# A change to a kernel

A Trainium2 kernel in raw Bass for eight cores. Each change is traced through the code before it is run; then its result is given, and at the end why.

## The inputs

From the reference program:

~~~python
D_MODEL = 2048
BATCH = 16
SEQ = 256
DEPTH = 1
DEC_BATCH = 4
DEC_SEQ = 2048
PAST_LEN = 256
GRID_W = 64
ATT_HEAD_DIM = 64
V_HEAD_DIM = 2 * ATT_HEAD_DIM
ATT_WIDTH = D_MODEL // 2
N_ATT_HEADS = ATT_WIDTH // V_HEAD_DIM
QK_WIDTH = N_ATT_HEADS * 2 * ATT_HEAD_DIM
SGU_WIDTH = D_MODEL // 2
SGU_GROUP_DIM = 128
N_SGU_GROUPS = SGU_WIDTH // SGU_GROUP_DIM
CHUNK = 128
MIX_WIDTH = ATT_WIDTH + SGU_WIDTH
IN_WIDTH = 2 * QK_WIDTH + ATT_WIDTH + 2 * SGU_WIDTH
D_FF = 4 * D_MODEL
Q_BLOCK = 128
ROPE_BASE = 10000.0
EPS = 1e-6
kernel_name = "hybrid_diffattn_sgu_dit_step"
def setup_inputs(seed: int = 0) -> dict:
    key = jax.random.key(seed)
    ks = jax.random.split(key, 24)
    f32 = jnp.float32
    nrm = lambda k, s, sc: jax.random.normal(k, s, f32) * sc
    L, D = DEPTH, D_MODEL
    return {
        "x_prompt": nrm(ks[0], (BATCH, SEQ, D), 1.0),
        "x_sample": nrm(ks[1], (DEC_BATCH, DEC_SEQ, D), 1.0),
        "cache_k": nrm(ks[2], (DEC_BATCH, L, PAST_LEN, N_ATT_HEADS, 2, ATT_HEAD_DIM), 1.0),
        "cache_v": nrm(ks[3], (DEC_BATCH, L, PAST_LEN, N_ATT_HEADS, V_HEAD_DIM), 1.0),
        "c": nrm(ks[4], (DEC_BATCH, D), 1.0),
        "c_ctx": nrm(ks[5], (D,), 1.0),
        "w_ada": nrm(ks[6], (L, D, 6 * D), 0.5 * D ** -0.5),
        "b_ada": nrm(ks[7], (L, 6 * D), 0.02),
        "norm1_w": 1.0 + nrm(ks[8], (L, D), 0.02),
        "norm2_w": 1.0 + nrm(ks[9], (L, D), 0.02),
        "w_in": nrm(ks[10], (L, D, IN_WIDTH), D ** -0.5),
        "q_norm_w": 1.0 + nrm(ks[11], (L, ATT_HEAD_DIM), 0.02),
        "k_norm_w": 1.0 + nrm(ks[12], (L, ATT_HEAD_DIM), 0.02),
        "lambda_q1": nrm(ks[13], (L, ATT_HEAD_DIM), 0.1),
        "lambda_k1": nrm(ks[14], (L, ATT_HEAD_DIM), 0.1),
        "lambda_q2": nrm(ks[15], (L, ATT_HEAD_DIM), 0.1),
        "lambda_k2": nrm(ks[16], (L, ATT_HEAD_DIM), 0.1),
        "subln_w": 1.0 + nrm(ks[17], (L, V_HEAD_DIM), 0.02),
        "sgu_norm_w": 1.0 + nrm(ks[18], (L, SGU_WIDTH), 0.02),
        "w_s": nrm(ks[19], (L, N_SGU_GROUPS, CHUNK, CHUNK), CHUNK ** -0.5),
        "b_s": 1.0 + nrm(ks[20], (L, N_SGU_GROUPS, CHUNK), 0.01),
        "w_o": nrm(ks[21], (L, MIX_WIDTH, D), MIX_WIDTH ** -0.5),
        "w_ff1": nrm(ks[22], (L, D, D_FF), D ** -0.5),
        "w_ff2": nrm(ks[23], (L, D_FF, D), D_FF ** -0.5),
    }
~~~

## The kernel

This version passes the check below. Parts that the changes do not touch are left out, as marked.

~~~python
import heapq
import math
from collections import deque
import numpy as np
import concourse.bass as bass
import concourse.mybir as mybir
from concourse.bass_utils import run_bass_kernel_spmd
F32 = mybir.dt.float32
BF16 = mybir.dt.bfloat16
AF = mybir.ActivationFunctionType
ALU = mybir.AluOpType
AX = mybir.AxisListType
D = 2048
# ... lines 14 to 17 left out
K = 1024
SB = 16512
# ... lines 20 to 30 left out
LAT = {"pe": 330.0, "act": 200.0, "dve": 150.0, "pool": 200.0}
class Node:
    __slots__ = ("eng", "dma", "sem", "val", "snap")
class Ev:
    __slots__ = ("done", "cbs")
    def __init__(self):
        self.done = False
        self.cbs = []
    def then(self, f):
        if self.done:
            f()
        else:
            self.cbs.append(f)
    def fire(self):
        self.done = True
        cbs, self.cbs = self.cbs, []
        for f in cbs:
            f()
class Pool:
    def __init__(self, S, items=()):
        self.S = S
# ... lines 52 to 54 left out
    def give(self, x):
        for r in self.want:
            if r[0] == "fix" and x in r[2]:
                r[2].discard(x)
                if not r[2]:
                    self.want.remove(r)
                    self.S.wake(r[3], None)
                return
        self.free.append(x)
        self.serve()
# ... lines 65 to 90 left out
class Sched:
    def __init__(self, nc):
        self.nc = nc
        self.eng = {"pe": nc.tensor, "act": nc.scalar, "dve": nc.vector, "pool": nc.gpsimd, "sp": nc.sync}
# ... lines 95 to 103 left out
        self.bank = [dict() for _ in range(8)]
# ... lines 105 to 110 left out
        self.seq = 0
# ... lines 112 to 121 left out
    def sbuf(self, name, shape, dt, off):
        h = self.nc.alloc_sbuf_tensor_at(name, list(shape), dt, offset=off)
        a = h[:]
        size = 2 if dt == BF16 else 4
        row = int(np.prod(shape[1:]))
        assert off % 32 == 0 and off + row * size <= SBEND, (name, off)
        self.tens[a.tensor.name] = ("s", off, row, size)
        return a
# ... lines 130 to 140 left out
        key = (ap.tensor.name, ap.offset, ap.ap)
# ... lines 142 to 162 left out
    def add(self, eng, fn, reads=(), writes=(), key=None, dr=(), dw=()):
        dma = key is not None
        deps = set()
        sr, sw, banks = [], [], set()
# ... lines 167 to 209 left out
        if dma and key in self.dlast:
# ... lines 211 to 231 left out
        wl = list(waits.items())
# ... lines 233 to 241 left out
        nd.eng = eng
# ... lines 243 to 279 left out
    def post(self, eng, cost, emit, lat, mode=None, nbytes=0, prio=None):
        ev = Ev()
        self.seq += 1
        heapq.heappush(self.q[eng], (self.prio if prio is None else prio, self.seq, ev, cost, emit, lat, mode, nbytes))
        self.backlog[eng] += cost
        self.at(0, lambda: self.dispatch(eng))
        return ev
# ... lines 287 to 289 left out
        _, _, ev, cost, emit, lat, mode, nbytes = heapq.heappop(self.q[eng])
# ... lines 291 to 335 left out
    def spawn(self, gen, prio):
        th = Thread()
        th.gen, th.prio, th.end = gen, prio, Ev()
        self.live += 1
        self.wake(th, None)
        return th.end
# ... lines 342 to 371 left out
            def one():
                n[0] -= 1
                if n[0] == 0:
                    self.wake(th, None)
# ... lines 376 to 384 left out
    def pick(self, costs):
        return min(costs, key=lambda e: max(self.until[e], self.now) + self.backlog[e] + costs[e])
    def is_ps(self, ap):
        return self.tens[ap.tensor.name][0] == "p"
    def mm(self, ops, mode="full", cost=None, prio=None):
        def fn(e):
            for o, l, r, st, sp in ops:
                ins = e.matmul(o, lhsT=l, rhs=r, start=st, stop=sp, skip_group_check=True)
            return ins
        if cost is None:
            cost = sum(count(o[2]) / 2.4 + 2.5 for o in ops) * 1.01
        return self.post("pe", cost, lambda: self.add("pe", fn, reads=[x for o in ops for x in (o[1], o[2])],
                                                      writes=[o[0] for o in ops]), LAT["pe"], mode=mode, prio=prio)
    def tr(self, ops, ident):
        def fn(e):
            for o, i in ops:
                ins = e.transpose(o, i, ident)
            return ins
        return self.post("pe", 57.0 * len(ops), lambda: self.add("pe", fn, reads=[o[1] for o in ops] + [ident],
                                                                 writes=[o[0] for o in ops]), LAT["pe"], mode="full")
    def cact(self, n, aps=0, accum=False):
        return (170 if n > 64 else 205) + 0.833 * n + 93 * aps + (190 if accum else 0)
    def cdve(self, aps, n, two=False, scal=0, accum=False):
# ... lines 408 to 416 left out
    def act(self, out, in_, func, bias=0.0, scale=1.0, accum=None):
        rd = [in_] + [x for x in (bias, scale) if not isinstance(x, float)]
        kw = {} if accum is None else {"accum_out": accum}
        return self.post("act", self.cact(count(in_), len(rd) - 1, accum is not None), lambda: self.add(
            "act", lambda e: e.activation(out=out, in_=in_, func=func, bias=bias, scale=scale, **kw),
            reads=rd, writes=[out] + ([accum] if accum is not None else [])), LAT["act"])
    def acts(self, ops, cost, table=()):
# ... lines 424 to 434 left out
    def tt(self, out, a, b, op, eng="dve"):
        if eng == "any":
            eng = self.pick({"dve": self.cdve((out, a, b), count(a), two=True), "pool": 150 + 2.5 * count(a)})
        cost = self.cdve((out, a, b), count(a), two=True) if eng == "dve" else 150 + 2.5 * count(a)
        return self.post(eng, cost, lambda: self.add(eng, lambda e: e.tensor_tensor(out=out, in0=a, in1=b, op=op),
                                                     reads=[a, b], writes=[out]), LAT[eng])
    def ts(self, out, a, s1, s2, op0, op1=ALU.bypass):
        rd = [a] + [x for x in (s1, s2) if x is not None and not isinstance(x, float)]
        kw = {} if s2 is None else {"op1": op1}
        return self.post("dve", self.cdve((out, a), count(a), scal=len(rd) - 1), lambda: self.add(
            "dve", lambda e: e.tensor_scalar(out=out, in0=a, scalar1=s1, scalar2=s2, op0=op0, **kw), reads=rd, writes=[out]), LAT["dve"])
    def affine(self, out, a, scale, bias):
        n = count(a)
        e = self.pick({"act": self.cact(n, 2 if bias is not None and scale is not None else 1), "dve": self.cdve((out, a), n, scal=2)})
        if scale is None:
            if e == "act":
                return self.act(out, a, AF.Identity, bias=bias)
            return self.ts(out, a, bias, None, ALU.add)
        if e == "act":
            if bias is None:
                return self.act(out, a, AF.Copy, scale=scale)
            return self.act(out, a, AF.Identity, bias=bias, scale=scale)
# ... lines 457 to 462 stand in the diff
        return self.post("dve", (140 + count(a)) / 0.96 + (85 if accum is not None else 0), lambda: self.add(
            "dve", lambda e: e.scalar_tensor_tensor(out=out, in0=a, scalar=s, in1=b, op0=op0, op1=op1, **kw),
            reads=rd, writes=[out] + ([accum] if accum is not None else [])), LAT["dve"])
    def copy(self, out, a, eng="any"):
        if eng == "any":
            eng = self.pick({"act": self.cact(count(a)), "dve": self.cdve((out, a), count(a))})
        if eng == "act":
            return self.act(out, a, AF.Copy)
        return self.post("dve", self.cdve((out, a), count(a)), lambda: self.add(
            "dve", lambda e: e.tensor_copy(out=out, in_=a), reads=[a], writes=[out]), LAT["dve"])
# ... lines 473 to 479 left out
    def load(self, out, src, key, cast=False, dr=(), prio=None, parts=1):
        if parts > 1:
# ... lines 482 to 484 left out
            def one():
                left[0] -= 1
                if not left[0]:
                    ev.fire()
# ... lines 489 to 491 left out
        eng = "pool" if cast else "sp"
# ... lines 493 to 495 left out
    def store(self, dst, in_, key, dw=(), prio=None, rows=128):
        nb = rows * count(in_) * (2 if in_.dtype == BF16 else 4)
        return self.post("sp", 450.0, lambda: self.add(
            "sp", lambda e: e.dma_start(out=dst, in_=in_), reads=[in_], key=key, dw=dw), 0, nbytes=nb, prio=prio)
    def turn(self, out, in_, key, sbuf_src=True, dr=(), prio=None):
        n = count(out)
        return self.post("sp", 300.0 + 1.7 * n, lambda: self.add(
            "sp", lambda e: e.dma_start_transpose(out=out, in_=in_), reads=[in_] if sbuf_src else [], writes=[out], key=key, dr=dr),
            0, nbytes=n * 256 * 2, prio=prio)
# ... lines 505 to 509 left out
def count(ap):
    return int(np.prod([n for _, n in ap.ap[1:]]))
def bview(ap, dims):
    return bass.AP(ap.tensor, ap.offset, [list(ap.ap[0])] + [list(d) for d in dims])
def flat(ap):
    n = len(ap.shape)
    if n == 2:
        return ap
    names = "abcd"[:n - 1]
    return ap.rearrange("p %s -> p (%s)" % (" ".join(names), " ".join(names)))
def build_program():
    nc = bass.Bass("TRN2", target_bir_lowering=False)
    def din(name, shape):
        return nc.dram_tensor(name, list(shape), F32, kind="ExternalInput").ap()
    def dout(name, shape):
        return nc.dram_tensor(name, list(shape), F32, kind="ExternalOutput").ap()
# ... lines 526 to 528 left out
    wa0 = din("wa0", [8, 128, 8192]); wa1 = din("wa1", [32, 128, 4096])
    bcol = din("bcol", [128, 4, 16, 2]); brow = din("brow", [16, 16, 32])
    nwc = din("nwc", [128, 2, 16, 2])
    wqkv = din("wqkv", [12, 128, 4096])
    wg = din("wg", [4, 128, 4096]); wu = din("wu", [8, 128, 2048]); wo = din("wo", [4, 128, 8192])
    wf1 = din("wf1", [32, 128, 4096]); wf2 = din("wf2", [32, 128, 4096])
    qkw = din("qkw", [128, 4, 64]); lamv = din("lamv", [128, 4, 64])
    sublnw = din("sublnw", [128, 128]); sgunw = din("sgunw", [128, 8])
# ... lines 537 to 544 left out
    def xrows(tt):
        return xp[tt * 128:(tt + 1) * 128, :] if tt < 4 else xs[(tt - 4) * 128:(tt - 3) * 128, :]
    def yrows(tt):
        return yp[tt * 128:(tt + 1) * 128, :] if tt < 4 else ys[(tt - 4) * 128:(tt - 3) * 128, :]
    S = Sched(nc)
    PS = S.psum("ps")
    PSB = PS.bitcast(BF16)
    banks = Pool(S, range(8))
    def bank(j):
        return PS[:, j * 512:(j + 1) * 512]
    def bank16(j):
        return PSB[:, j * 1024:(j + 1) * 1024]
# ... lines 557 to 562 left out
    identb = const("identb", [128, 128], BF16)
    scT = const("scT", [128, 16, 32], BF16)
    A1 = const("A1", [128, 16, 2]); S1 = const("S1", [128, 16, 2])
    A2 = const("A2", [128, 16, 2]); S2 = const("S2", [128, 16, 2])
    nw_t = const("nw_t", [128, 2, 16, 2]); bcol_t = const("bcol_t", [128, 4, 16, 2])
    sel_t = const("sel_t", [128, 2]); subw = const("subw", [128, 128]); sgw = const("sgw", [128, 8])
    qkw_t = const("qkw_t", [128, 4, 64])
    neglam = const("neglam", [128, 1]); epsc = const("epsc", [128, 1])
    gp = const("gp", [16, 4, 32])
    gsts = Pool(S, [const("gst%d" % i, [16, 32]) for i in range(2)])
    brs = [const("br%d" % i, [16, 32]) for i in range(2)]
    stats = Pool(S, [const("st%d" % i, [128, 8]) for i in range(24)])
    modc = const("modc", [128, 4, 2])
    assert o[0] <= 6 * K, o[0]
    cosq = S.sbuf("cosq", [128, 8, 64], BF16, SB + 6 * K); sinq = S.sbuf("sinq", [128, 8, 64], BF16, SB + 7 * K)
# ... lines 578 to 588 stand in the diff
    KT, QT, VV = [], [], []
    for i in range(2):
        b = b0 + i * SLOT
        KT.append(S.sbuf("KT%d" % i, [128, 22, 2, 128], BF16, b))
        QT.append(S.sbuf("QT%d" % i, [128, 12, 2, 128], BF16, b + 11264))
        VV.append(S.sbuf("VV%d" % i, [128, 22, 2, 130], BF16, b + 11264 + 6144))
    slot1 = b0 + SLOT
    z1 = b0 + 2 * SLOT
    p1 = z1 + 16 * K
    sqs = Pool(S, [S.sbuf("sq%d" % i, [128, 512], F32, z1 + i * 2048) for i in range(2)])
    t1s = Pool(S, [S.sbuf("t1", [128, 512], F32, z1 + 4096)])
    t2s = Pool(S, [S.sbuf("t2", [128, 512], F32, z1 + 6144)])
    t3s = Pool(S, [S.sbuf("t3", [128, 512], F32, SB + 12 * K)])
    kr = [S.sbuf("kr%d" % i, [128, 512], BF16, z1 + 8192 + i * 1024) for i in range(8)]
    krs = Pool(S, range(8))
    Pt = [S.sbuf("P%d" % i, [128, 2, 1024], BF16, p1 + i * 4096) for i in range(3)]
    Ps = Pool(S)
    modl = S.sbuf("modl", [128, 256], F32, p1 + 12 * K)
# ... lines 607 to 623 stand in the diff
    def link(op, ev):
        op.then(ev.fire)
# ... lines 626 to 660 stand in the diff
        a = S.memset(scT, 0.0)
        yield S.act(cE_t, cT_t, AF.Exp, scale=-1.0)
        yield S.act(cE_t, cE_t, AF.Ln, bias=1.0)
# ... lines 664 to 686 stand in the diff
        yield ops + [ld]
        yield [S.tt(dst.rearrange("p t (h d) -> p t h d", h=2), bview(tab[:, 0, 0:1], ((32, n), (0, 2), (1, 32))),
                    bview(qkw_t[:, w, 0:1], ((0, n), (32, 2), (1, 32))), ALU.mult) for dst, n, w in ((cosk, 16, 2), (cosq, 8, 0))]
        yield S.load(tab, rsin, "tab", cast=False)
        for dst, n, w in ((sink, 16, 3), (sinq, 8, 1)):
            for hf in range(2):
                done.append(S.stt(dst[:, :, hf * 32:hf * 32 + 32], tab[:, 0:n, :], 2.0 * hf - 1.0,
                                  qkw_t[:, w:w + 1, hf * 32:hf * 32 + 32].to_broadcast([128, n, 32]), ALU.mult, ALU.mult))
        done.append(S.ts(subw, subw, 1.0 - LAM_INIT, None, ALU.mult))
        yield [S.tt(lam_p[:, j, :], lam_t[:, 2 * j, :], lam_t[:, 2 * j + 1, :], ALU.mult) for j in range(2)]
        st = yield stats
        yield S.red(st[:, 0:2], lam_p)
        yield S.act(st[:, 2:4], st[:, 0:2], AF.Exp)
        yield S.tt(neglam, st[:, 3:4], st[:, 2:3], ALU.subtract)
        yield S.ts(neglam, neglam, -LAM_INIT, None, ALU.add)
# ... lines 702 to 709 stand in the diff
        yield S.mm([(b[:, i * 2:i * 2 + 2], mod[:, i * 128:(i + 1) * 128], sel_t, i == 0, i == m - 1) for i in range(m)],
                   mode="f32", cost=110.0 * m)
        src = b[:, 0:2 * m].rearrange("p (k r) -> p k r", r=2)
        bc = bcol_t[:, 2 * which + ch, k0:k0 + m, :]
        A, B = (A1, S1) if which == 0 else (A2, S2)
        if ch == 0:
            yield S.tt(B[:, k0:k0 + m, :], src, bc, ALU.add)
        else:
            yield S.tt(modc[:, 0:m, :], src, bc, ALU.add)
            yield S.stt(A[:, k0:k0 + m, :], modc[:, 0:m, :], 1.0, nw_t[:, which, k0:k0 + m, :], ALU.add, ALU.mult)
    def ada0():
        yield [sc_ev, const_ev]
        for u in range(8):
# ... lines 723 to 731 stand in the diff
            if u % 2 == 1:
                mod_ev[u // 2].fire()
# ... lines 734 to 745 stand in the diff
    def early_tile(tt):
        yield [xnev[tt], ident_ev]
        src = xn[xnbuf[tt]]
        last = []
        for q in range(2):
            j = yield banks
            yield S.tr([(bank16(j)[:, i * 128:(i + 1) * 128], src[:, (q * 8 + i) * 128:(q * 8 + i + 1) * 128]) for i in range(8)], identb)
            c = S.copy(hT[:, q * 8:q * 8 + 8, tt * 128:(tt + 1) * 128], bank16(j).rearrange("p (k t) -> p k t", k=8))
            c.then(lambda j=j: banks.give(j))
            last.append(c)
# ... lines 756 to 790 stand in the diff
    QTev = [evs(6) for _ in range(4)]
    VVev = [evs(11) for _ in range(4)]
    proj_end, att_end, sc_end, av_done = evs(4), evs(5), evs(5), evs(5)
    outs = [t2s] + [t3s] * 3
    chains = {p: [] for p in range(4)}
    for e in (att_end, sc_end, av_done):
        e[4].fire()
    def chain_qk(b, kind, t0, p, op):
# ... lines 799 to 815 stand in the diff
        yield S.red(st, g8(sq))
# ... lines 817 to 831 stand in the diff
                    ops.append(S.tt(bview(kf[:, hf * 16:hf * 16 + 1], ((64, 8), (32, 2), (1, 16))),
# ... lines 833 to 856 stand in the diff
        ct, sn = (cosq, sinq) if kind == "q" else (cosk, sink)
        ops = [S.tt(bview(t1, ((256, 2), (64, 4), (1, 64))), bview(zn, ((256, 2), (64, 4), (1, 64))),
                    bview(ct[:, ti, :], ((64, 2), (0, 4), (1, 64))), ALU.mult, eng="any" if PO else "dve")]
        d3 = ((256, 2), (64, 4), (1, 32))
        for hf in range(2):
# ... lines 862 to 872 stand in the diff
        s = p % 2
        yield [op, att_end[p - 2 if p >= 2 else 4]]
        dst = VV[s][:, t0:t0 + 2, :, 0:128]
        v4 = lambda a: a.rearrange("p (t h d) -> p t h d", t=2, h=2)
        sv_rows = sv[t0 * 128:(t0 + 2) * 128, p * 256:(p + 1) * 256].rearrange("(t p) n -> p t n", p=128) if t0 < 4 else None
        if t0 < 4:
            vf = yield outs[p]
            yield S.copy(vf, bank(b))
            banks.give(b)
            yield S.copy(dst, v4(vf))
        else:
            yield S.copy(dst, v4(bank(b)))
            banks.give(b)
        VVev[p][t0 // 2].fire()
        if t0 < 4:
            S.store(sv_rows, vf.rearrange("p (t n) -> p t n", t=2), "sk").then(lambda: S.at(STORE_SLACK if p else 0.0, lambda: outs[p].give(vf)))
# ... lines 889 to 894 stand in the diff
                              "cv%d" % t, cast=True))
        kj = yield krs
        ops.append(S.load(kr[kj].rearrange("p (t n) -> p t n", t=2), ck[:, p * 256:(p + 1) * 256].rearrange("(t p) n -> p t n", p=128),
                          "ck", cast=True))
        yield ops
        VVev[p][10].fire()
        yield S.turn(KT[s][:, 20:22].rearrange("p t h n -> p (t h) n"), kr[kj], "kr%d" % kj)
        krs.give(kj)
        KTev[p][10].fire()
    def spawn_chain(b, kind, t0, p, op):
        g = chain_v(b, t0, p, op) if kind == "v" else chain_qk(b, kind, t0, p, op)
        chains[p].append(S.spawn(g, CH if p == 0 else 22))
    def proj_bank(W, kind, t0, p):
        b = yield banks
        for i in range(2):
            for k0 in range(0, 16, 4):
                op = S.mm([(bank(b)[:, i * 256:(i + 1) * 256], hts(kc, t0 + i), W[:, kc, :], kc == 0, kc == 15) for kc in range(k0, k0 + 4)])
# ... lines 912 to 967 stand in the diff
    ada_end, ada_mm_end = Ev(), Ev()
    def ada1():
        def row_sums(c, u, stores):
            yield stores
            yield gtok
            b = brs[u % 2]
            yield [S.load(b, brow[:, c * 8 + u, :], "br%d" % (u % 2)), S.load(gp, bass.AP(gpart.tensor, (c * 8 + u) * 2048, [[32, 16], [512, 4], [1, 32]]), "gp", dr=[("gp", c, u, r) for r in range(2)])]
            yield ROW_SLACK
            gst = yield gsts
            yield S.red(gst, bview(gp, ((1, 32), (32, 4))))
# ... lines 978 to 984 left out
        def tiles(i0, i1, w, name, m):
            nxt = S.load(flat(w), wa1[i0], name, cast=True, parts=4)
            for i in range(i0, i1):
# ... lines 988 to 991 left out
                j = yield banks
                yield ada_mm(w, bank(j), 256)
                if i < i1 - 1:
                    nxt = S.load(flat(w), wa1[i + 1], name, cast=True, parts=4)
                yield S.copy(m, bank(j)[:, 0:256])
                if chunk < 2:
                    yield from ada_cols(m, bank(j), 256, chunk, u * 2, 1)
                    banks.give(j)
                else:
                    banks.give(j)
# ... lines 1002 to 1008 stand in the diff
        ada_end.fire()
        yield wo_end
        yield h2raw
        yield from tiles(24, 32, g2w, "g2w", modf)
        yield ends
        link(gate_load(1, g2_t), g2_ev)
    att_ev = [evs(8) for _ in range(6)]
    Stok, Otok = Pool(S, [0]), Pool(S, [0])
    O = [bank(4), bank(5)]
    def finalize(h, q0, op):
        yield op
        st = yield stats
# ... lines 1021 to 1034 left out
        t0 = q0 // 128
# ... lines 1036 to 1039 left out
    def attention(p):
# ... lines 1041 to 1047 left out
        items = []
# ... lines 1049 to 1101 left out
            def one():
                left[0] -= 1
                if left[0] == 0:
                    Stok.give(0)
# ... lines 1106 to 1159 left out
        for n, (nb, t0) in enumerate(GORD):
# ... lines 1161 to 1182 left out
        ops = [S.load(flat(bs_t), bsb, "bsb")]
# ... lines 1184 to 1280 left out
        for tt in range(12):
# ... lines 1282 to 1287 left out
        for tt in range(12):
# ... lines 1289 to 1304 left out
        for tt in range(12):
# ... lines 1306 to 1331 left out
        st = yield stats
        sto = link(S.store(x1d[tt], xw[b], "x1d%d" % b, dw=[("x1", tt)]), x1_ev[tt])
        yield S.act(xm[j], xw[b], AF.Square, accum=st[:, 0:1])
# ... lines 1335 to 1375 left out
    def ff():
# ... lines 1377 to 1410 left out
        for rd in range(8):
            if rd == 0:
                seq = [(j, f, tb) for j in (0, 1) for f in range(2) for tb in (0, 1)] + [(j, f, 2) for j in (0, 1) for f in range(2)]
                seq += [(j, f, tb) for j in (2, 3) for f in range(2) for tb in range(3)]
            else:
                seq = [(j, f, tb) for j in range(4) for f in range(2) for tb in range(3)]
            last = {u[0]: i for i, u in enumerate(seq)}
            a_ev = {}
            for i, (j, f, tb) in enumerate(seq):
                k = ("1", rd, j)
                yield [wf_ev[k]] + ([h2_ev[tb]] if rd == 0 else [])
                W = wf_t[wfbuf[k]].rearrange("p (k n) -> p k n", k=16)
# ... lines 1423 to 1427 left out
                if last[j] == i:
                    op.then(lent[k].fire if k in lent else lambda k=k: wfs.give(wfbuf[k]))
            for nb in range(4):
                k = ("2", rd, nb)
                yield wf_ev[k]
                W = wf_t[wfbuf[k]].rearrange("p (k n) -> p k n", k=8)
                for tt in range(12):
                    if nb == 0 and tt % 4 == 0:
                        yield [a_ev[fc, tt // 4] for fc in range(8)]
                    b = yield banks
                    op = S.mm([(bank(b), aT[:, fc, tt * 128:(tt + 1) * 128], W[:, fc, :], fc == 0, fc == 7) for fc in range(8)])
# ... lines 1439 to 1457 stand in the diff
    for p in range(1, 4):
        S.spawn(proj(p), 30)
    for p in range(4):
        S.spawn(attention(p), 10)
    S.spawn(gates(), 32)
    S.spawn(small_loads(), 17)
# ... lines 1464 to 1474 left out
    S.wait_all_stores([k for k in S.dlast if k[:3] == "acc" or k[:2] == "sk"])
# ... lines 1476 to 1491 left out
def kernel(x_prompt, x_sample, cache_k, cache_v, c, c_ctx, w_ada, b_ada, norm1_w, norm2_w, w_in,
# ... lines 1493 to 1503 left out
    wa0 = np.stack([x for b in range(4) for x in (a_sc1[b], a_sh1[b])])
    wa1 = np.concatenate([_pack(wa[:, ch * D:(ch + 1) * D], 256) for ch in (3, 4, 2, 5)])
    qkv = [_pack(dperm(win[:, 0:1024]), 256), _pack(dperm(win[:, 1024:2048]), 256), _pack(win[:, 2048:3072], 256)]
# ... lines 1507 to 1549 left out
    outs = res.results
# ... lines 1551 to 1561 left out
~~~

## The check

Each version is built for the chip and then run in the instruction-level simulator with its race detector on. The run must end, and the outputs must be finite and agree with the reference within bounds. A version can fail by a data race, a semaphore race, a deadlock, NaN or inf, wrong values, a read of memory that it has not written, or a refusal by the build. The simulator fills memory that was never written with NaN and refuses most reads of bytes that still belong to an earlier tile.

## Change 1, to the kernel above

~~~diff
--- before.py
+++ after.py
@@ -457,6 +457,15 @@
         if bias is None:
             return self.ts(out, a, scale, None, ALU.mult)
         return self.ts(out, a, scale, bias, ALU.mult, ALU.add)
+    def scale(self, out, a, s):
+        n = count(a)
+        e = self.pick({"act": self.cact(n, 1), "dve": self.cdve((out, a), n, scal=1), "pool": 150 + 0.9 * n})
+        if e == "act":
+            return self.act(out, a, AF.Copy, scale=s)
+        if e == "dve":
+            return self.ts(out, a, s, None, ALU.mult)
+        return self.post("pool", 150 + 0.9 * n, lambda: self.add(
+            "pool", lambda e: e.tensor_scalar(out=out, in0=a, scalar1=s, scalar2=None, op0=ALU.mult), reads=[a, s], writes=[out]), LAT["pool"])
     def stt(self, out, a, s, b, op0, op1, accum=None):
         rd = [a, b] + ([s] if not isinstance(s, float) else [])
         kw = {} if accum is None else {"accum_out": accum}
@@ -578,11 +587,11 @@
     cosk = S.sbuf("cosk", [128, 16, 64], BF16, SB + 8 * K); sink = S.sbuf("sink", [128, 16, 64], BF16, SB + 10 * K)
     hT = S.sbuf("hT", [128, 16, NTOK], BF16, SB + 14 * K)
     h2T = hT
-    hO = S.sbuf("hO", [128, 16, 1024], BF16, SB + 62 * K)
+    hO = S.sbuf("hO", [128, 4, 16, 256], BF16, SB + 62 * K)
     def hts(kc, tt, n=1):
         if tt < 12:
             return hT[:, kc, tt * 128:(tt + n) * 128]
-        return hO[:, kc, (tt - 12) * 128:(tt - 12 + n) * 128]
+        return hO[:, (tt - 12) // 2, kc, (tt % 2) * 128:(tt % 2 + n) * 128]
     wring = [S.sbuf("wr%d" % i, [128, 16, 256], BF16, SB + (94 + 8 * i) * K) for i in range(3)]
     SLOT = 28864
     b0 = SB + 118 * K
@@ -607,17 +616,32 @@
     ots = Pool(S, [S.sbuf("ot%d" % i, [128, 256], F32, p1 + (13 + i) * K) for i in range(2)])
     on = [S.sbuf("on%d" % i, [128, 256], BF16, p1 + 15 * K + i * 512) for i in range(4)]
     ons = Pool(S, range(4))
-    ada = [S.sbuf("ada%d" % i, [128, 16, 512], BF16, b) for i, b in enumerate((SB + 62 * K, SB + 78 * K, b0))]
-    adas = Pool(S, range(3))
-    xt = [S.sbuf("xt%d" % i, [128, D], F32, b) for i, b in enumerate((p1, p1 + 8 * K, slot1))]
-    xts = Pool(S, range(3))
-    xn = [S.sbuf("xn%d" % i, [128, D], BF16, slot1 + (8 + 4 * i) * K) for i in range(5)]
-    xns = Pool(S, range(5))
+    NPART = 6
+    ada = [S.sbuf("ada%d" % i, [128, 4, 512], BF16, b0 + i * 4 * K) for i in range(NPART)]
+    adas = Pool(S, range(NPART))
+    xt = [S.sbuf("xt%d" % i, [128, D], F32, b) for i, b in enumerate((SB + 86 * K, SB + 78 * K, slot1 + 17408, z1 + 4 * K, p1, p1 + 8 * K))]
+    xts = Pool(S, range(4))
+    xta, xtb, xtp = Pool(S), Pool(S), Pool(S)
+    xpool = [xts] * 12 + [xta, xtb, xta, xtb, xtb, xta, xta, xtp]
+    xn = [S.sbuf("xn%d" % i, [128, D], BF16, slot1 + i * 4 * K) for i in (2, 3, 0, 1)]
+    xns, xno = Pool(S, range(4)), Pool(S)
     mod0 = S.sbuf("mod0", [128, 512], F32, z1)
     cT_t = S.sbuf("cT_t", [128, 16, 2], F32, z1 + 2048)
     cE_t = S.sbuf("cE_t", [128, 16, 2], F32, z1 + 2048 + 128)
     lam_t = S.sbuf("lam_t", [128, 4, 64], F32, z1 + 2304)
     lam_p = S.sbuf("lam_p", [128, 2, 64], F32, z1 + 3328)
+    slices = [S.sbuf("wsl%d" % i, [128, 4, 256], BF16, b0 + 24 * K + i * 2048) for i in range(2)]
+    slcs = Pool(S, range(2))
+    OWN = range(0, 12, 2)
+    VU = [(1, "v", t) for t in (4, 6, 8, 10, 0, 2)] + [(0, "v", t) for t in OWN]
+    KU = [(0, "k", t) for t in (4, 6, 8, 10, 0, 2)] + [(0, "q", t) for t in (4, 6, 0, 2, 8, 10)]
+    where = {u: SB + (78 * K + i * 2048 if i < 4 else 62 * K + (i - 4) * 2048) for i, u in enumerate(VU)}
+    for i, u in enumerate(KU):
+        where[u] = p1 + i * 2048 if i < 8 else slot1 + (i - 8) * 2048
+    LATE = VU[:4] + KU[8:]
+    KN = KU
+    acc1 = {k: S.sbuf("ac_%d%s%d" % k, [128, 512], F32, b) for k, b in where.items()}
+    drained = {k: Ev() for k in where}
     tab = S.sbuf("tab", [128, 16, 32], F32, SB + 12 * K)
     def evs(n):
         return [Ev() for _ in range(n)]
@@ -626,35 +650,51 @@
         return op
     def rsqrt(out, in_, scale):
         return S.acts([(out, in_, AF.Ln, epsc[:, 0:1], scale), (out, out, AF.Exp, 0.0, -0.5)], 480.0)
-    EARLY = 6
     PO, RP, CH, NX, EG = 1, 20, 20, 18, 11
-    ada_ev, xev, xnev, raw_ev = [evs(4) for _ in range(8)], evs(20), evs(20), evs(EARLY)
-    mod_ev, h_ev = evs(4), evs(4)
+    ada_ev, xev, xnev, raw_ev = [evs(4) for _ in range(8)], evs(20), evs(20), evs(12)
+    mod_ev, h_ev = evs(4), [evs(3) for _ in range(4)]
     sc_ev, ident_ev, const_ev, tab_ev, lam_ev = Ev(), Ev(), Ev(), Ev(), Ev()
-    group_ev = {}
-    W0 = {k: Ev() for k in "qkv"}
+    own_x, ho_free, slot1_ev, wr2_ev, ada_out = Ev(), evs(4), Ev(), Ev(), Ev()
+    group_ev = {t: Ev() for t in range(12, 20, 2)}
+    W0 = {(k, b): Ev() for k in ("k0", "v0", "q0", "v1") for b in range(4)}
+    W0s = {}
     xbuf, xnbuf = {}, {}
+    adabuf = {}
     def loads0():
         def ada_load(u):
-            j = yield adas
-            adabuf[u] = j
             for i in range(4):
-                c = slice(i * 2048, (i + 1) * 2048)
-                link(S.load(flat(ada[j])[:, c], wa0[u][:, c], "big%d_%d" % (j, i), cast=True), ada_ev[u][i])
-        def w_load(i):
-            link(S.load(flat(wring[i]), wqkv[i], "wr%d" % i, cast=True, parts=4), W0["qkv"[i]])
-        yield from ada_load(0)
+                j = yield adas
+                adabuf[u, i] = j
+                link(S.load(flat(ada[j]), wa0[u][:, i * 2048:(i + 1) * 2048], "ad%d" % j, cast=True), ada_ev[u][i])
+        def w_load(k, b):
+            c = slice(b * 1024, (b + 1) * 1024)
+            src = wqkv[3 * int(k[1]) + "qkv".index(k[0])][:, c]
+            if k != "q0":
+                i = ("k0", "v0", "v1").index(k)
+                W0s[k, b] = wring[i][:, 4 * b:4 * b + 4, :], None
+                link(S.load(flat(wring[i])[:, c], src, "wr%d_%d" % (i, b), cast=True), W0[k, b])
+            else:
+                j = yield slcs
+                W0s[k, b] = slices[j], j
+                link(S.load(flat(slices[j]), src, "wsl%d" % j, cast=True), W0[k, b])
         link(S.load(identb, ident, "ident", cast=True), ident_ev)
-        yield from ada_load(1)
-        w_load(0)
-        yield from ada_load(2)
-        w_load(1)
-        for u in range(3, 8):
-            yield from ada_load(u)
-        adabuf_ev.fire()
-        w_load(2)
-    adabuf = {}
-    adabuf_ev = Ev()
+        plan = ["x0", "x1", "a0", "x2", "x3", "a1", "v0", "k0", "q0", "x4", "x5", "x6", "x7", "v1", "x8", "x9", "x10", "x11"]
+        for b in range(4):
+            for it in plan if b == 0 else ["a%d" % (2 * b), "a%d" % (2 * b + 1), "v1", "v0", "k0", "q0"]:
+                if it[0] == "x":
+                    yield from x_load(int(it[1:]), xts)
+                elif it[0] == "a":
+                    yield from ada_load(int(it[1:]))
+                else:
+                    yield from w_load(it, b)
+        ada_out.fire()
+        for tt in range(12, 20):
+            yield from x_load(tt, xpool[tt])
+    def x_load(tt, pool):
+        j = yield pool
+        xbuf[tt] = j
+        q = tt >= 2
+        link(S.load(xt[j], xrows(tt), "x%s%d" % ("q" if q else "", j), cast=q), xev[tt])
     def loads1():
         yield link(S.load(cT_t, cT, "cT"), Ev())
         S.memset(epsc, EPS)
@@ -664,23 +704,30 @@
         yield [a, S.act(cE_t, cE_t, AF.Exp, scale=-1.0)]
         yield link(S.tt(scT[:, :, 0:2], cT_t, cE_t, ALU.mult), sc_ev)
     def x_loads():
-        def one(tt):
-            j = yield xts
-            xbuf[tt] = j
-            q = tt >= EARLY
-            link(S.load(xt[j], xrows(tt), "x%s%d" % ("q" if q else "", j), cast=q), xev[tt])
-        for tt in range(2):
-            yield from one(tt)
         yield [S.load(bcol_t, bcol, "bcol"), S.load(nw_t, nwc, "nwc"), S.load(sel_t, selsum, "sel")]
         const_ev.fire()
-        for tt in range(2, EARLY):
-            yield from one(tt)
-        ops = [S.load(qkw_t, qkw, "qkw"), S.load(lam_t, lamv, "lamv"), S.load(subw, sublnw, "subw"), S.load(sgw, sgunw, "sgw"),
-               ]
+        yield xev[11]
+        ops = [S.load(qkw_t, qkw, "qkw"), S.load(lam_t, lamv, "lamv"), S.load(subw, sublnw, "subw"), S.load(sgw, sgunw, "sgw")]
         S.spawn(tables(ops), 28)
-        yield adabuf_ev
-        for tt in range(EARLY, 20):
-            yield from one(tt)
+        yield xnev[:12]
+        S.spawn(staging(), 12)
+        yield raw_ev
+        xno.give(0)
+        xno.give(1)
+        own_x.fire()
+    def staging():
+        xta.give(0)
+        yield [drained[k] for k in VU[:4]]
+        xtb.give(1)
+        yield [drained[k] for k in KU[:4]]
+        xtp.give(4)
+        yield [drained[k] for k in KU[4:8]]
+        xtp.give(5)
+        yield [drained[k] for k in KU[8:]]
+        xno.give(2)
+        xno.give(3)
+        yield xnev[12:20] + [group_ev[18]]
+        slot1_ev.fire()
     def tables(ops):
         done = []
         ld = S.load(tab, rcos, "tab", cast=False)
@@ -702,8 +749,8 @@
         stats.give(st)
         yield done
         tab_ev.fire()
-    def ada_mm(W, b, n, ks=range(16)):
-        return S.mm([(b[32 * (kc % 4):32 * (kc % 4) + 32, 0:n], scT[:, kc, :], W[:, kc, :], kc < 4, kc >= 12) for kc in ks],
+    def ada_mm(W, b, n, ks=range(16), k0=0):
+        return S.mm([(b[32 * (kc % 4):32 * (kc % 4) + 32, 0:n], scT[:, kc, :], W[:, kc - k0, :], kc < 4, kc >= 12) for kc in ks],
                     mode="col", cost=0.108 * n * len(ks))
     def ada_cols(mod, b, n, ch, k0, which):
         m = n // 128
@@ -723,9 +770,9 @@
             j = yield banks
             for i in range(4):
                 yield ada_ev[u][i]
-                op = ada_mm(ada[adabuf[u]], bank(j), 512, range(4 * i, 4 * i + 4))
+                op = ada_mm(ada[adabuf[u, i]], bank(j), 512, range(4 * i, 4 * i + 4), 4 * i)
+                op.then(lambda u=u, i=i: adas.give(adabuf[u, i]))
             yield op
-            adas.give(adabuf[u])
             yield S.copy(mod0, bank(j))
             yield from ada_cols(mod0, bank(j), 512, 1 if u % 2 == 0 else 0, (u // 2) * 4, 0)
             banks.give(j)
@@ -734,12 +781,15 @@
     def norm_x(tt):
         yield xev[tt]
         b = xbuf[tt]
-        j = yield xns
+        j = yield xns if tt < 12 else xno
         st = yield stats
         yield S.act(xn[j], xt[b], AF.Square, accum=st[:, 0:1])
         yield rsqrt(st[:, 1:2], st[:, 0:1], 1.0 / D)
-        yield S.affine(xn[j], xt[b], st[:, 1:2], None)
-        xts.give(b)
+        if tt >= 12:
+            yield S.scale(xn[j], xt[b], st[:, 1:2])
+        else:
+            yield S.affine(xn[j], xt[b], st[:, 1:2], None)
+        xpool[tt].give(b)
         stats.give(st)
         xnbuf[tt] = j
         xnev[tt].fire()
@@ -756,35 +806,33 @@
         xns.give(xnbuf[tt])
         yield last
         raw_ev[tt].fire()
-    def early_mod():
+    def early_mod(g):
         for b in range(4):
-            yield [mod_ev[b]] + raw_ev
-            ops = []
-            for t0, n, r in ((0, 4, 0), (4, EARLY - 4, 1)):
-                for kc in range(b * 4, b * 4 + 4):
-                    ops.append(S.affine(hts(kc, t0, n), hts(kc, t0, n), A1[:, kc, r:r + 1], S1[:, kc, r:r + 1]))
-            yield ops
-            h_ev[b].fire()
+            yield [mod_ev[b]] + raw_ev[4 * g:4 * g + 4]
+            r = 0 if g == 0 else 1
+            yield [S.affine(hts(kc, 4 * g, 4), hts(kc, 4 * g, 4), A1[:, kc, r:r + 1], S1[:, kc, r:r + 1]) for kc in range(b * 4, b * 4 + 4)]
+            h_ev[b][g].fire()
     def late_group(t0, n):
         yield xnev[t0:t0 + n] + [mod_ev[3]]
-        r = 0 if t0 < 4 else 1
         ends = []
+        m = 8 // n
         def out(j, k2, op):
             yield op
             ops = []
-            for kc in (2 * k2, 2 * k2 + 1):
-                c = (kc % 2) * n * 128
-                ops.append(S.affine(hts(kc, t0, n), bank16(j)[:, c:c + n * 128], A1[:, kc, r:r + 1], S1[:, kc, r:r + 1]))
+            for kc in range(m * k2, m * k2 + m):
+                c = (kc % m) * n * 128
+                ops.append(S.affine(hts(kc, t0, n), bank16(j)[:, c:c + n * 128], A1[:, kc, 1:2], S1[:, kc, 1:2]))
             yield ops
             banks.give(j)
-        for k2 in range(8):
+        yield ho_free[(t0 - 12) // 2]
+        for k2 in range(16 // m):
             j = yield banks
-            op = S.tr([(bank16(j)[:, (c * n + i) * 128:(c * n + i + 1) * 128], xn[xnbuf[t0 + i]][:, (2 * k2 + c) * 128:(2 * k2 + c + 1) * 128])
-                       for c in range(2) for i in range(n)], identb)
+            op = S.tr([(bank16(j)[:, (c * n + i) * 128:(c * n + i + 1) * 128], xn[xnbuf[t0 + i]][:, (m * k2 + c) * 128:(m * k2 + c + 1) * 128])
+                       for c in range(m) for i in range(n)], identb)
             ends.append(S.spawn(out(j, k2, op), EG))
         yield op
         for i in range(n):
-            xns.give(xnbuf[t0 + i])
+            xno.give(xnbuf[t0 + i])
         yield ends
         group_ev[t0].fire()
     KTev = [evs(11) for _ in range(4)]
@@ -799,17 +847,22 @@
         s = p % 2
         g8 = lambda a: a.rearrange("p (g d) -> p g d", d=64)
         yield op
-        z = bank(b)
+        key = (p, kind, t0)
+        kept = b is None
+        z = acc1[key] if kept else bank(b)
         sq = yield sqs
         st = yield stats
-        early = p > 0 and t0 >= 4
-        if p > 0 and t0 < 4:
+        early = kept or p > 0 and t0 >= 4
+        if kept:
+            yield S.act(sq, z, AF.Square)
+        elif p > 0 and t0 < 4:
             z = yield t1s
             yield [S.act(sq, bank(b), AF.Square), S.copy(z, bank(b))]
             banks.give(b)
         elif early:
             kj = yield krs
-            yield [S.act(sq, z, AF.Square), S.copy(kr[kj], z)]
+            zn = kr[kj]
+            yield [S.act(sq, z, AF.Square), S.copy(zn, z)]
             banks.give(b)
         else:
             yield S.act(sq, z, AF.Square)
@@ -817,15 +870,23 @@
         yield rsqrt(st, st, 1.0 / 64)
         rb = bview(st, ((1, 8), (0, 64)))
         if t0 < 4:
-            yield S.tt(g8(sq), g8(z), rb, ALU.mult)
-            if p > 0:
+            if kept:
+                sqs.give(sq)
+                yield S.tt(g8(z), g8(z), rb, ALU.mult)
+                sq = z
+            else:
+                yield S.tt(g8(sq), g8(z), rb, ALU.mult)
+            if kept:
+                pass
+            elif p > 0:
                 t1s.give(z)
             else:
                 banks.give(b)
             stats.give(st)
             kj = yield krs
+            zn = kr[kj]
             wi = 0 if kind == "q" else 2
-            ops = [S.tt(g8(kr[kj]), g8(sq), bview(qkw_t[:, wi, :], ((0, 8), (1, 64))), ALU.mult)]
+            ops = [S.tt(g8(zn), g8(sq), bview(qkw_t[:, wi, :], ((0, 8), (1, 64))), ALU.mult)]
             if kind == "k":
                 kf = yield outs[p]
                 for hf in range(2):
@@ -833,24 +894,50 @@
                                     bview(sq[:, hf * 32:hf * 32 + 1], ((64, 8), (16, 2), (1, 16))),
                                     bview(qkw_t[:, wi, hf * 32:hf * 32 + 1], ((0, 8), (16, 2), (1, 16))), ALU.mult))
             yield ops
-            sqs.give(sq)
+            if kept:
+                drained[key].fire()
+            else:
+                sqs.give(sq)
             if kind == "k":
                 S.store(sk[t0 * 128:(t0 + 2) * 128, p * 256:(p + 1) * 256].rearrange("(t p) n -> p t n", p=128),
                         kf.rearrange("p (t n) -> p t n", t=2), "sk").then(lambda: S.at(STORE_SLACK if p else 0.0, lambda: outs[p].give(kf)))
         else:
             sqs.give(sq)
-            if not early:
+            if kept:
                 kj = yield krs
-                yield S.tt(g8(kr[kj]), g8(z), rb, ALU.mult)
-                banks.give(b)
-            yield S.spawn(rope(kr[kj], kind, t0 - 4, rb if early else None), 23 if p else RP + (1 if kind == 'q' else 0))
+                out = kr[kj]
+                yield S.spawn(rope_in(z, kind, t0 - 4, rb, out, drained[key]), 18.4 + 0.1 * KU.index(key))
+                zn = out
+            else:
+                if not early:
+                    kj = yield krs
+                    zn = kr[kj]
+                    yield S.tt(g8(zn), g8(z), rb, ALU.mult)
+                    banks.give(b)
+                yield S.spawn(rope(zn, kind, t0 - 4, rb if early else None), 23 if p else RP + (1 if kind == 'q' else 0))
             stats.give(st)
         dst = QT[s] if kind == "q" else KT[s]
         yield att_end[p - 2 if p >= 2 else 4]
-        yield S.turn(dst[:, t0:t0 + 2].rearrange("p t h n -> p (t h) n"), kr[kj], "kr%d" % kj)
+        if p == 1:
+            yield slot1_ev
+        yield S.turn(dst[:, t0:t0 + 2].rearrange("p t h n -> p (t h) n"), zn, "kr%d" % kj)
         krs.give(kj)
         (QTev if kind == "q" else KTev)[p][t0 // 2].fire()
-    def rope(zn, kind, ti, rb=None):
+    def rope_in(z, kind, ti, rb, out, dead):
+        yield tab_ev
+        pool = (t1s, t2s)[ti // 2 % 2]
+        t2 = yield pool
+        ct, sn = (cosq, sinq) if kind == "q" else (cosk, sink)
+        d3 = ((256, 2), (64, 4), (1, 32))
+        yield [S.tt(bview(t2[:, hf * 32:hf * 32 + 1], d3), bview(z[:, 32 - hf * 32:33 - hf * 32], d3),
+                    bview(sn[:, ti, hf * 32:hf * 32 + 1], ((64, 2), (0, 4), (1, 32))), ALU.mult) for hf in range(2)]
+        z4 = bview(z, ((256, 2), (64, 4), (1, 64)))
+        yield S.tt(z4, z4, bview(ct[:, ti, :], ((64, 2), (0, 4), (1, 64))), ALU.mult, eng="pool")
+        yield S.tt(z, z, t2, ALU.add, eng="pool")
+        pool.give(t2)
+        yield S.tt(out.rearrange("p (g d) -> p g d", d=64), z.rearrange("p (g d) -> p g d", d=64), rb, ALU.mult)
+        dead.fire()
+    def rope(zn, kind, ti, rb=None, out=None, dead=None):
         yield tab_ev
         t1 = yield t1s
         t2 = yield t2s
@@ -862,11 +949,15 @@
             ops.append(S.tt(bview(t2[:, hf * 32:hf * 32 + 1], d3), bview(zn[:, 32 - hf * 32:33 - hf * 32], d3),
                             bview(sn[:, ti, hf * 32:hf * 32 + 1], ((64, 2), (0, 4), (1, 32))), ALU.mult))
         yield ops
+        if dead is not None:
+            dead.fire()
+        if out is None:
+            out = zn
         if rb is None:
-            yield S.tt(zn, t1, t2, ALU.add, eng="any")
+            yield S.tt(out, t1, t2, ALU.add, eng="any")
         else:
             yield S.tt(t1, t1, t2, ALU.add, eng="any")
-            yield S.tt(zn.rearrange("p (g d) -> p g d", d=64), t1.rearrange("p (g d) -> p g d", d=64), rb, ALU.mult)
+            yield S.tt(out.rearrange("p (g d) -> p g d", d=64), t1.rearrange("p (g d) -> p g d", d=64), rb, ALU.mult)
         t1s.give(t1)
         t2s.give(t2)
     def chain_v(b, t0, p, op):
@@ -889,6 +980,8 @@
     def cached(p):
         s = p % 2
         yield att_end[p - 2 if p >= 2 else 4]
+        if p == 1:
+            yield own_x
         ops = [S.memset(VV[s][:, :, :, 128:130], 1.0)]
         for t in range(2):
             ops.append(S.load(VV[s][:, 20 + t, :, 0:128], cv[t * 128:(t + 1) * 128, p * 256:(p + 1) * 256].rearrange("p (h d) -> p h d", d=128),
@@ -912,56 +1005,89 @@
         spawn_chain(b, kind, t0, p, op)
         return op
     w_free = Pool(S)
-    v0_end = Ev()
+    v_done = Ev()
+    def kept_bank(p, kind, t0, b, j, op):
+        key = (p, kind, t0)
+        a = acc1[key]
+        yield op
+        if b == 0:
+            yield S.copy(a, bank(j))
+            banks.give(j)
+        elif b < 3:
+            yield S.tt(a, a, bank(j), ALU.add)
+            banks.give(j)
+        elif kind != "v":
+            e = S.tt(a, a, bank(j), ALU.add)
+            e.then(lambda: banks.give(j))
+            chains[p].append(S.spawn(chain_qk(None, kind, t0, p, e), 18.5 + 0.1 * KU.index(key)))
+        else:
+            dst = VV[p][:, t0:t0 + 2, :, 0:128]
+            v4 = lambda x: x.rearrange("p (t h d) -> p t h d", t=2, h=2)
+            if t0 < 4:
+                vf = yield outs[p]
+                yield S.tt(vf, a, bank(j), ALU.add)
+                banks.give(j)
+                drained[key].fire()
+                yield S.copy(dst, v4(vf))
+                S.store(sv[t0 * 128:(t0 + 2) * 128, p * 256:(p + 1) * 256].rearrange("(t p) n -> p t n", p=128),
+                        vf.rearrange("p (t n) -> p t n", t=2), "sk").then(lambda: outs[p].give(vf))
+            else:
+                yield S.tt(dst, v4(a), v4(bank(j)), ALU.add)
+                banks.give(j)
+                drained[key].fire()
+            VVev[p][t0 // 2].fire()
     def proj0():
-        first = []
         for b in range(4):
-            yield [h_ev[b], W0["q"], W0["k"]]
             if b == 0:
-                for t0 in range(0, EARLY, 2):
-                    for k in range(2):
-                        j = yield banks
-                        first.append((j, k, t0))
-            for j, k, t0 in first:
-                op = S.mm([(bank(j)[:, i * 256:(i + 1) * 256], hts(kc, t0 + i), wring[k][:, kc, :], b == 0 and kc == 0 and i == 0, kc == 15)
-                           for i in range(2) for kc in range(b * 4, b * 4 + 4)])
-                if b == 3:
-                    spawn_chain(j, "qk"[k], t0, 0, op)
-        yield W0["v"]
-        chains[0].append(S.spawn(cached(0), 21))
-        for t0 in range(0, EARLY, 2):
-            yield from proj_bank(wring[2], "v", t0, 0)
-        for t0 in range(EARLY, 20, 2):
-            g = max(x for x in group_ev if x <= t0)
-            yield group_ev[g]
-            for k, kind in enumerate("qkv"):
-                if kind == "q" and t0 >= 12:
-                    continue
-                op = yield from proj_bank(wring[k], kind, t0, 0)
-                if kind == "q" and t0 == 10:
-                    op.then(lambda: w_free.give(0))
-                if kind == "k" and t0 == 18:
-                    op.then(lambda: w_free.give(1))
-        op.then(v0_end.fire)
+                seq = [(int(k[1]), k[0], t) for g in range(3) for k in ("k0", "q0", "v0", "v1") for t in (4 * g, 4 * g + 2)]
+                seq = [x for x in seq if x not in LATE] + LATE
+            else:
+                seq = VU + KU
+            for n, u in enumerate(seq):
+                p, kind, t0 = u
+                k = "%s%d" % (kind, p)
+                yield [h_ev[b][t0 // 4], W0[k, b]] + ([own_x] if b == 0 and u in LATE else [])
+                j = yield banks
+                W, sl = W0s[k, b]
+                op = S.mm([(bank(j)[:, i * 256:(i + 1) * 256], hts(kc, t0 + i), W[:, kc - 4 * b, :], kc == 4 * b, kc == 4 * b + 3)
+                           for i in range(2) for kc in range(4 * b, 4 * b + 4)])
+                S.spawn(kept_bank(p, kind, t0, b, j, op), 13)
+                if sl is not None and not any(x[1] == "q" for x in seq[n + 1:]):
+                    op.then(lambda sl=sl: slcs.give(sl))
+        op.then(lambda: chains[0].append(S.spawn(cached(0), 21)))
+        for t0 in range(12, 20, 2):
+            yield group_ev[t0]
+            for i, kv in enumerate(((0, "k"), (0, "v"), (1, "v"))):
+                op = yield from proj_bank(wring[i], kv[1], t0, kv[0])
+                if t0 == 18:
+                    op.then(lambda i=i: w_free.give(i) if i < 2 else v_done.fire())
         op.then(proj_end[0].fire)
+    def half_free(h):
+        yield [drained[k] for k in VU[4 * h + 4:4 * h + 8]] if h < 2 else xnev[12:17] if h == 2 else xnev[12:19]
+        ho_free[h].fire()
     ORD = "kqv"
     wev = {}
-    blocks = [(p, k) for p in range(1, 4) for k in ORD] + [(4, k) for k in range(4)]
+    blocks = [(1, "k"), (1, "q")] + [(p, k) for p in range(2, 4) for k in ORD] + [(4, k) for k in range(4)]
     for k in blocks:
         wev[k] = Ev()
     wslot = {}
     def w_loads():
+        def one(p, k, j):
+            wslot[p, k] = j
+            link(S.load(flat(wring[j]), wg[k] if p == 4 else wqkv[3 * p + "qkv".index(k)], "wr%d" % j, cast=True, parts=4), wev[p, k])
         for p, k in blocks:
             j = yield w_free
-            wslot[p, k] = j
-            link(S.load(flat(wring[j]), wg[k] if p == 4 else wqkv[3 * p + "qkv".index(k)], "wr%d" % j, cast=True, parts=4), wev[p, k])
+            one(p, k, j)
     def proj(p):
         yield [proj_end[p - 1]]
         chains[p].append(S.spawn(cached(p), 21))
         for k in ORD:
+            if (p, k) not in wev:
+                continue
             yield wev[p, k]
             j = wslot[p, k]
-            for t0 in (0, 4, 6, 2, 8, 10) + (() if k == "q" else (12, 14, 16, 18)):
+            seq = (0, 4, 6, 2, 8, 10) + (() if k == "q" else (12, 14, 16, 18))
+            for t0 in seq:
                 op = yield from proj_bank(wring[j], k, t0, p)
             op.then(lambda j=j: w_free.give(j))
         op.then(proj_end[p].fire)
@@ -1002,7 +1128,7 @@
                     stores = [S.store(gpart[chunk - 2, u, :, r, :], m[r::32, :], "gp%d" % r, dw=[("gp", chunk - 2, u, r)], rows=4) for r in range(2)]
                     ends.append(S.spawn(row_sums(chunk - 2, u, stores), 16))
                     yield stores
-        yield v0_end
+        yield v_done
         yield from tiles(0, 24, wring[2], "wr2", modl)
         ada_mm_end.fire()
         yield ends
@@ -1439,19 +1565,20 @@
                     S.spawn(out2(b, rd, nb, tt, op), 20)
                 op.then(lambda k=k: wfs.give(wfbuf[k]))
     nc.scalar.preload_act_table_set(LN_SET)
-    for g in (6, 8, 12, 16):
-        group_ev[g] = Ev()
     S.spawn(loads1(), 0)
     S.spawn(loads0(), 1)
     S.spawn(x_loads(), 2)
     S.spawn(ada0(), 3)
     for tt in range(20):
         S.spawn(norm_x(tt), NX)
-    for tt in range(EARLY):
+    for tt in range(12):
         S.spawn(early_tile(tt), 6)
-    S.spawn(early_mod(), 5)
-    for t0, n in ((6, 2), (8, 4), (12, 4), (16, 4)):
-        S.spawn(late_group(t0, n), 12)
+    for g in range(3):
+        S.spawn(early_mod(g), 5)
+    for t0 in range(12, 20, 2):
+        S.spawn(late_group(t0, 2), 12)
+    for h in range(4):
+        S.spawn(half_free(h), 12)
     S.spawn(proj0(), 14)
     S.spawn(w_loads(), 4)
     S.spawn(ada1(), 16)
~~~

### Trace

1. Hunks in order.
 - `scale`: new op on act, dve or pool.
 - `hO` becomes `[128, 4, 16, 256]`, and `hts` follows it.
 - `ada` becomes six 4 KiB parts; `xt` has six places, `xn` four. Slices, `acc1` and `drained` are new.
 - `loads0` has a `plan`; x loads go there. `x_loads` and `staging` hand over pools.
 - `ada_mm` gets `k0`. `norm_x` uses `xno` and `xpool`. `early_mod` works per group, `late_group` in pairs.
 - `chain_qk` gets a kept path; `rope_in` is new. `cached(1)` waits `own_x`.
 - `kept_bank` and `half_free` are new, and `proj0` gets a new body. `blocks` loses (1,"v"), and `v_done` replaces `v0_end`.

2. Bytes from `b0`. The ada parts fill b0..b0+24576 and the slices end at 28672, below `SLOT` 28864. VV0 starts at b0+17408 with 520 bytes per tile, so own tiles 0..11 end at 23648, inside ada 4 and 5. These are written only from b=3 on, after `h_ev[3]`, which follows `mod_ev[3]`, when the last ada matmul has read its part. Slices lie under VV0 tiles 13 to 21. Those are written by `cached(0)`, spawned on the last own matmul, and by the later t0>=12 chains. KT0 and QT0 turns come from chains that also start at b=3. Closed.

3. Bytes of the partial sums. VU[0..3] sit at 78K..86K, under `xt[1]`; VU[4..11] at 62K..78K. KU[0..7] sit at p1..p1+16K; KU[8..11] at slot1..slot1+8K, under `xn[2]` and `xn[3]` (bases slot1 and slot1+4K). Exactly VU[:4] and KU[8:] form `LATE`, and at b=0 they wait `own_x`, fired after `xnev[:12]` and all `raw_ev`. Both the x tiles and the transposes have been read by then.

4. Does hO overwrite a live sum or x tile? Blocks are 8 KiB each. Block 0 (62K) waits VU[4:8], block 1 waits VU[8:12]: the same bytes. Block 2 is `xt[1]`, used by tiles 13, 15, 16 through `xtb`; it waits `xnev[12:17]`. Block 3 is `xt[0]`, used by 12, 14, 17, 18 through `xta`; it waits `xnev[12:19]`. VU[:4] were drained before `xtb.give(1)`. Tile 19 uses `xt[4]` at p1..p1+8K after KU[:4]. Each matches.

5. `hts` indices: tt=12 gives block 0, columns 0..127; tt=15 gives block 1, columns 128..255; tt=18 with n=2 gives block 3, 0..255. In `late_group` m=4, so four trips of eight 128-column transposes fill a `bank16` of 1024 columns, and `c=(kc%4)*256` reads them back. Every late tile is a sample tile, so index 1 in A1 and S1 is right. Left-out readers of `hts` cannot be tested.

6. Weights. A block is 4*256=1024 columns, and `W0s` is the matching view, indexed `kc-4*b`. v1 is `wqkv[5]`. `ada_mm(..., range(4i,4i+4), 4i)` indexes 0..3, with start on kc<4 and stop on kc>=12. The ring holds k0, v0, v1 complete after b=3, in the order that the t0>=12 loop enumerates.
 Slice trips: b=0 takes 0, b=1 takes 1, and b=2 waits for 0, given by the last q of b=0 (KU[11], last in `LATE`). That needs `own_x` and h_ev[0], whose loads all precede b=1. No cycle.

7. PSUM flags: per bank, i=0 runs 4 matmuls with start at kc=4b, then i=1 starts. The Trainium skill's PSUM page says `first_mm` clears the written bits of the whole bank, not data. The i=0 half is already complete, so nothing is lost. The four partial banks are summed in fp32, the first three in `acc1` (copy, add, add), then the final add.

8. Could the b=1 add on one sum be issued before the b=0 copy? The closest pair is VU[0]: last units of b=0 are VU[0..3], KU[8..11], then VU[0] again. Eight units lie from one to the next, the bank pool holds 8, and `ada0` also borrows one. The ninth needs `h_ev[1]`, then a freed bank and eight more matmuls. A copy on the other engine could finish slightly out of turn, but not by a whole pass. Not enforced by an event, yet remote.

9. The kept chain, t0>=4: square of z, reduce, rsqrt, then `rope_in`. Rotated halves of z go to t2 first (a `yield` on both), then z is multiplied by cos in place, t2 added, and rb applied. The square was read before. rb is per head and commutes with the rotation. For t0<4, sq is returned before `sq = z`, and it is not given twice, since the later give is under `else`. `bank(b)` with b None is never evaluated. `drained` fires after the last z read in both.

10. Scratch aliases. `t3` shares SB+12K with `tab`, and `outs[1]` is now used by v1 tiles 0 and 2 at b=3, with no wait on `tab_ev`. Is a table lost? `tables` spawns after `xev[11]`, in the b=0 plan; b=3 needs ada units 2 to 7, 4 MiB of fp32 each, so about 24 MiB of DMA lies between, against two 2 KiB-per-partition loads and a few vector ops. Same for `lam_t` under sq1. Priority 28 is low, but the engines idle while DMA runs. This rests on time, with a large margin.
 `mod0` under sq0 is finished by `mod_ev[3]`; `xt[3]` under t1, t2, kr0..3 is finished by `raw_ev`.

11. Slot 1. The KT1 and QT1 turns of `chain_qk` wait `slot1_ev`, after `xnev[12:20]` and `group_ev[18]`. Group 16's reads: chains with `p == 1` of kind k or q start in `proj(1)`, after `proj_end[0]`, hence after all groups were projected. VV1 starts at slot1+17408, clear of `xn` (ends 16384) and KU[8:]; `xt[2]` there was last used by own tiles.
 `cached(1)` is likewise spawned after `proj_end[0]`.

12. Deadlock in `xno`: tiles 12 and 13 take 0 and 1; group 12 needs `mod_ev[3]` and VU[4:8] drained, neither needing xno. It returns both for 14 and 15; slots 2 and 3 come after KU[8:]. x loads are issued in order. `xtb.give(1)` needs only b=3 v1 units. `t2s` and `t3s` holders release after a store or an add, none waiting for a bank. VVev[1]: 0..5 by `kept_bank`, 6..9 by `chain_v`, 10 by `cached(1)`. `proj(1)` skips v and takes `op` from q. `w_free` gets 0 and 1; ring 2 goes to `ada1` on `v_done`.

13. `modl` at p1+12K lies under KU[6]. Its first write follows `v_done`, twelve projected banks after b=3, plus a load; KU[6] drains well before. The attention's `Ps` release is left out; no verdict rests on it.

14. `scale` on pool: SBUF fp32 in, bf16 out, `[P,1]` fp32 scalar. No PSUM operand, so the ban on GpSimd touching PSUM is not met. The Trainium skill does not say whether this op is refused there. `rope_in` on pool also uses SBUF only.

15. Weighing: no certain fault found. The riskiest new access is the write of `t3` over `tab`, closed only by `h_ev[3]` coming some 24 MiB of loads after the tables start. Next are unseen users of changed names. The forecast is a pass.

Verdict before the run: it passes the check (chance of passing: 77 in 100).

### Result

The version passed the check. It also gave the right result on a Trainium2 chip.

## Why change 1 passed

A near version read memory that it had not written, or went out of bounds:

~~~text
RuntimeError: Attempt to read data for sbuf tensor wsl1_149 (id: 112) accessed memory that's potentially conflicting with
  - VV0_98 (line 123, 
~~~

From that version to this one:

~~~diff
--- before.py
+++ after.py
@@ -609,5 +609,4 @@
     t2s = Pool(S, [S.sbuf("t2", [128, 512], F32, z1 + 6144)])
     t3s = Pool(S, [S.sbuf("t3", [128, 512], F32, SB + 12 * K)])
-    t12 = Pool(S, [S.sbuf("t12_%d" % i, [128, 512], F32, z1 + 4096 + 2048 * i) for i in range(2)])
     kr = [S.sbuf("kr%d" % i, [128, 512], BF16, z1 + 8192 + i * 1024) for i in range(8)]
     krs = Pool(S, range(8))
@@ -927,5 +926,6 @@
     def rope_in(z, kind, ti, rb, out, dead):
         yield tab_ev
-        t2 = yield t12
+        pool = (t1s, t2s)[ti // 2 % 2]
+        t2 = yield pool
         ct, sn = (cosq, sinq) if kind == "q" else (cosk, sink)
         d3 = ((256, 2), (64, 4), (1, 32))
@@ -935,5 +935,5 @@
         yield S.tt(z4, z4, bview(ct[:, ti, :], ((64, 2), (0, 4), (1, 64))), ALU.mult, eng="pool")
         yield S.tt(z, z, t2, ALU.add, eng="pool")
-        t12.give(t2)
+        pool.give(t2)
         yield S.tt(out.rearrange("p (g d) -> p g d", d=64), z.rearrange("p (g d) -> p g d", d=64), rb, ALU.mult)
         dead.fire()
@@ -1055,5 +1055,5 @@
                 if sl is not None and not any(x[1] == "q" for x in seq[n + 1:]):
                     op.then(lambda sl=sl: slcs.give(sl))
-        chains[0].append(S.spawn(cached(0), 21))
+        op.then(lambda: chains[0].append(S.spawn(cached(0), 21)))
         for t0 in range(12, 20, 2):
             yield group_ev[t0]
~~~

The tightest reuse is `VV[0]` over the q0 weight slices. `wsl1` occupies b0+26624 to 28672. `VV0` starts at b0+17408 with 520 bytes per tile, so tiles 17 to 21 touch it. `cached(0)` memsets columns 128:130 of every tile and loads tiles 20 and 21.

`S.mm` only posts a matmul; `self.add` runs later, from the scheduler's queue. The near version spawned `cached(0)` directly once `proj0` had posted its last own matmul. Its wait, `att_end[4]`, is already fired, so its writes could be emitted before posted matmuls that read `slices[1]`, which holds q0 block 3. The message says exactly that kind of thing: a read of `wsl1` meets bytes that conflict with `VV0`. Which `VV0` write it was is not shown; the memset or a `cv` load is likely.

Here `op.then(lambda: chains[0].append(S.spawn(cached(0), 21)))` spawns it only after the last own matmul's event, by which time the earlier slice reads on the same queue should be emitted (the dispatch code is left out). The rule, that bytes may not be rewritten before the old tile's last read is emitted, comes from the check and the message.

The near diff also drops `t12`, a second pool over the bytes of `t1s` and `t2s`. The message does not name it, and its failure alone is not run.

The trace in hindsight. The forecast was right. Step 2 decided it: the slices lie under `VV0` tiles 13 to 21, and `cached(0)` is "spawned on the last own matmul". It did not separate posting from emission, which is where the near version broke, and step 15 ranked another place as riskiest. False in step 15: "closed only by `h_ev[3]`"; `proj0` also waits `W0[k, b]`, here the v1 block 3 load. Steps 8, 10 and 13 rest on timing, and step 13 leaves the `Ps` release to omitted lines. The result shows that these held in this run and that the Pool `tensor_scalar` of step 14 built if it was picked.

To carry over. When a scheduler posts instructions and emits them later, and a buffer is reused under another name, check that the new writer is spawned from, or waits for, the last old reader's event or one that follows it, not merely after the line that posts it.
